# A change to a kernel

A Trainium2 kernel in Tile for eight cores. Each change is traced through the code before it is run; then its result is given, and at the end why.

## The inputs

From the reference program:

~~~python
D_MODEL = 1024
BATCH = 1
SEQ = 256
DEPTH = 2
N_MIXERS = 2
N_MOBA_LAYERS = (DEPTH + 1) // 2
N_DIFF_LAYERS = DEPTH // 2
MOBA_HEAD_DIM = 64
MOBA_HEADS = D_MODEL // MOBA_HEAD_DIM
MOBA_BLOCK = 256
MOBA_TOPK = 3
MOBA_Q_CHUNK = 16
DIFF_HEAD_DIM = 64
DIFF_HEADS = D_MODEL // (2 * DIFF_HEAD_DIM)
DIFF_Q_BLOCK = 128
D_FF = 4 * D_MODEL
ROPE_THETA = 500000.0
MOBA_ROT = MOBA_HEAD_DIM // 4
DIFF_ROT = DIFF_HEAD_DIM // 4
DEEPNORM_ALPHA = (2.0 * DEPTH) ** 0.25
DEEPNORM_BETA = (8.0 * DEPTH) ** -0.25
LN_EPS = 1e-5
SUBLN_EPS = 1e-5
ADA_SCALE = 0.1
NEG_INF = -1e30
kernel_name = "moba_diffattn_deepnorm_adaln_hybrid"
_drawn_inputs = setup_float32
def setup_float32(seed: int = 0) -> dict:
    key = jax.random.key(0)
    ks = jax.random.split(key, 20)
    D = D_MODEL
    nrm = lambda k, shape: jax.random.normal(k, shape, dtype=jnp.float32)
    in_col_scale = jnp.concatenate([jnp.ones((2 * D,), jnp.float32),
                                    jnp.full((D,), DEEPNORM_BETA, jnp.float32)])
    return {
        "x": nrm(ks[0], (BATCH, SEQ, D)),
        "c": nrm(ks[1], (BATCH, D)),
        "moba_w_in": nrm(ks[2], (N_MOBA_LAYERS, D, 3 * D)) * D ** -0.5 * in_col_scale,
        "moba_w_out": nrm(ks[3], (N_MOBA_LAYERS, D, D)) * D ** -0.5 * DEEPNORM_BETA,
        "diff_w_in": nrm(ks[4], (N_DIFF_LAYERS, D, 3 * D)) * D ** -0.5 * in_col_scale,
        "diff_w_out": nrm(ks[5], (N_DIFF_LAYERS, D, D)) * D ** -0.5 * DEEPNORM_BETA,
        "diff_lam_q1": nrm(ks[6], (N_DIFF_LAYERS, DIFF_HEAD_DIM)) * 0.1,
        "diff_lam_k1": nrm(ks[7], (N_DIFF_LAYERS, DIFF_HEAD_DIM)) * 0.1,
        "diff_lam_q2": nrm(ks[8], (N_DIFF_LAYERS, DIFF_HEAD_DIM)) * 0.1,
        "diff_lam_k2": nrm(ks[9], (N_DIFF_LAYERS, DIFF_HEAD_DIM)) * 0.1,
        "diff_subln_g": 1.0 + 0.02 * nrm(ks[10], (N_DIFF_LAYERS, 2 * DIFF_HEAD_DIM)),
        "ada_w": nrm(ks[11], (DEPTH, D, 6 * D)) * D ** -0.5 * ADA_SCALE,
        "ada_b": 0.02 * nrm(ks[12], (DEPTH, 6 * D)),
        "ln_g": 1.0 + 0.02 * nrm(ks[13], (DEPTH, 2, D)),
        "ln_b": 0.02 * nrm(ks[14], (DEPTH, 2, D)),
        "mlp_w_up": nrm(ks[15], (DEPTH, D, D_FF)) * D ** -0.5,
        "mlp_w_down": nrm(ks[16], (DEPTH, D_FF, D)) * D_FF ** -0.5 * DEEPNORM_BETA,
    }
def setup_float32(seed=0):
    import zlib
    import numpy as np
    out = dict(_drawn_inputs(seed))
    spreads = {}
    factors = {'diff_lam_q1': 200.0, 'diff_lam_k1': 3.524, 'diff_lam_k2': 200.0, 'diff_subln_g': 22.343}
    for name, (base, spread) in spreads.items():
        noise = np.random.default_rng([zlib.crc32(name.encode()), seed]).standard_normal(out[name].shape)
        drawn = base * np.exp(spread * noise) if base else spread * noise
        out[name] = __import__('jax').numpy.asarray(drawn.astype(out[name].dtype))
    for name, factor in factors.items():
        out[name] = (out[name] * factor).astype(out[name].dtype)
    return out
def setup_inputs():
    return {k: jnp.asarray(v).astype(jnp.bfloat16) for k, v in setup_float32(0).items()}
~~~

## The kernel

This version passes the check below.

~~~python
import math
import numpy as np
import ml_dtypes
import concourse.bass as bass
from concourse import mybir
BF = mybir.dt.bfloat16
F32 = mybir.dt.float32
AF = mybir.ActivationFunctionType
OP = mybir.AluOpType
AX = mybir.AxisListType
D, SEQ, NC = 1024, 256, 8
ALPHA = 4.0 ** 0.25
EPS = 1e-5
LAM_INIT = 0.8 - 0.6 * math.exp(-0.3)
ALL8 = ("core_a", "core_b", "hbm")
def input_shard_spec():
    return {
        "c": (None, ALL8),
        "ada_w": (None, ALL8, None),
        "moba_w_out": (None, ALL8, None),
        "diff_w_out": (None, ALL8, None),
        "mlp_w_up": (None, None, ALL8),
        "mlp_w_down": (None, ALL8, None),
    }
def _consts():
    p = np.arange(128)
    r = p % 64
    ident = np.eye(128, dtype=np.float32)
    rot = np.zeros((128, 128), np.float32)
    for m in range(128):
        if r[m] < 8:
            rot[m + 8, m] = 1.0
        elif r[m] < 16:
            rot[m - 8, m] = 1.0
    tri = np.where(np.arange(128)[None, :] <= p[:, None], 0.0, -1e30).astype(np.float32)
    zero = np.zeros((128, 128), np.float32)
    mask = np.concatenate([zero, tri], 1)
    pos = np.arange(SEQ, dtype=np.float32)
    inv = (500000.0 ** (-np.arange(0, 16, 2, dtype=np.float32) / 16)).astype(np.float32)
    ang = pos[None, :] * inv[:, None]
    cos, sin = np.cos(ang), np.sin(ang)
    c = np.ones((128, SEQ), np.float32)
    s = np.zeros((128, SEQ), np.float32)
    for m in range(128):
        if r[m] < 16:
            c[m] = cos[r[m] % 8]
            s[m] = -sin[r[m]] if r[m] < 8 else sin[r[m] - 8]
    tab = np.concatenate([c[:, :128], s[:, :128], c[:, 128:], s[:, 128:]], 1)
    small = np.concatenate([ident, rot, mask], 1).astype(ml_dtypes.bfloat16)
    return small, tab.astype(ml_dtypes.bfloat16)
def kernel(tc, ins, outs):
    nc = tc.nc
    out = outs[0]
    small_np, tab_np = _consts()
    small_d = nc.inline_tensor(small_np, name="k_small")
    tab_d = nc.inline_tensor(tab_np, name="k_tab")
    group = [list(range(NC))]
    SYNC = mybir.DependencyInfo(mybir.DependencyClass.Sync, mybir.DependencyReason.DATA)
    V, S, PE, G = nc.vector, nc.scalar, nc.tensor, nc.gpsimd
    import contextlib
    ctx = contextlib.ExitStack()
    with ctx:
        wp = ctx.enter_context(tc.sbuf_pool(name="wp", bufs=1))
        pp = ctx.enter_context(tc.psum_pool(name="pp", bufs=7))
        pw = ctx.enter_context(tc.psum_pool(name="pw", bufs=1))
        ctx.enter_context(tc.manual_schedule())
        def sb(shape, dt, name, tag=None):
            return wp.tile(shape, dt, name=name, tag=tag or name)
        def ps(shape=(128, 512), dt=F32):
            return pp.tile(list(shape), dt, name="ps", tag="ps")
        warm_in = sb([128, 512], BF, "warm_in")
        V.memset(warm_in[:], 1.0)
        warm_out = pw.tile([128, 512], F32, name="warm")
        def warm(n):
            for _ in range(n):
                PE.matmul(warm_out[:], lhsT=warm_in[:, 0:128], rhs=warm_in[:], start=True, stop=True)
        ccol = sb([128, 1], BF, "ccol")
        S.dma_start(out=ccol[:], in_=ins["c"][0, :].rearrange("(p x) -> p x", x=1))
        small = sb([128, 512], BF, "small")
        S.dma_start(out=small[:, 0:256], in_=small_d[:, 0:256])
        S.preload_act_table_set("natural_log_exp_and_others")
        ada_w = ins["ada_w"]
        ADA = [(0, 0, 16), (0, 16, 8), (0, 24, 24), (1, 0, 24), (1, 24, 24)]
        ADN = [n for _, _, n in ADA]
        ada = [sb([128, n * 128], BF, f"ada{i}") for i, n in enumerate(ADN)]
        def load_ada(i, pieces=1):
            l, o, n = ADA[i]
            w = n * 128 // pieces
            return [nc.sync.dma_start(out=ada[i][:, j * w:(j + 1) * w], in_=ada_w[l, :, o * 128 + j * w:o * 128 + (j + 1) * w])
                    for j in range(pieces)]
        load_ada(0, 2)
        pid = nc.sync.partition_id()
        pidv = nc.vector.partition_id()
        wqkv = [sb([128, 8, 384], BF, f"wqkv{l}") for l in range(2)]
        def load_wqkv(l, js, ks=None):
            w = ins["moba_w_in" if l == 0 else "diff_w_in"]
            r = []
            for j in js:
                for k in ks or (0,):
                    kk = slice(k, k + 4) if ks else slice(0, 8)
                    src = w[0, :, bass.ds(pid * 128 + j * 1024, 128)].rearrange("(k p) n -> p k n", p=128)[:, kk, :]
                    r.append(nc.sync.dma_start(out=wqkv[l][:, kk, j * 128:(j + 1) * 128], in_=src))
            return r
        wout = [sb([128, 1024], BF, f"wout{l}") for l in range(2)]
        wup = [sb([128, 8, 512], BF, f"wup{l}") for l in range(2)]
        wdn = [sb([128, 4, 1024], BF, f"wdn{l}") for l in range(2)]
        def load_wout(l):
            w = ins["moba_w_out" if l == 0 else "diff_w_out"]
            return [nc.sync.dma_start(out=wout[l][:], in_=w[0, :, :])]
        def load_wup(l, ks):
            src = ins["mlp_w_up"][l, :, :].rearrange("(k p) n -> p k n", p=128)
            return [nc.sync.dma_start(out=wup[l][:, k:k + 4, :], in_=src[:, k:k + 4, :]) for k in ks]
        def load_wdn(l, ks=(0, 2)):
            src = ins["mlp_w_down"][l, :, :].rearrange("(k p) n -> p k n", p=128)
            return [nc.sync.dma_start(out=wdn[l][:, k:k + 2, :], in_=src[:, k:k + 2, :]) for k in ks]
        xrow = sb([128, 2, 1024], BF, "xrow")
        for i in range(2):
            nc.sync.dma_start(out=xrow[:, i, :], in_=ins["x"][0, i * 128:(i + 1) * 128, :])
        load_wqkv(0, (0,), (0,))
        brow = sb([96, 128], BF, "brow")
        G.dma_start(out=brow[:], in_=ins["ada_b"].rearrange("l (t p) -> (l t) p", p=128))
        lrow = sb([65, 128], BF, "lrow")
        lamr = sb([1, 4, 64], BF, "lamr")
        def load_rows():
            d = nc.sync.dma_start
            r = [d(out=lrow[0:32, :], in_=ins["ln_g"].rearrange("l i (t p) -> (l i t) p", p=128)),
                 d(out=lrow[32:64, :], in_=ins["ln_b"].rearrange("l i (t p) -> (l i t) p", p=128)),
                 d(out=lrow[64:65, :], in_=ins["diff_subln_g"][:, :])]
            for j, nm in enumerate(["diff_lam_q1", "diff_lam_k1", "diff_lam_q2", "diff_lam_k2"]):
                r.append(d(out=lamr[:, j, :], in_=ins[nm][:, :]))
            return r
        tab = sb([128, 512], BF, "tab")
        ident = small[:, 0:128]
        rot = small[:, 128:256]
        mask = (small[:, 384:512], small[:, 256:512])
        modE = [sb([128, 8, n], F32, f"modE{i}") for i, n in enumerate(ADN)]
        modM = [sb([128, n], F32, f"modM{i}") for i, n in enumerate(ADN)]
        yE = [[sb([128, 8, 128], BF, f"yE{i}{t}") for t in range(2)] for i in range(4)]
        hE = [[sb([128, 1024], BF, f"hE{i}{t}") for t in range(2)] for i in range(3)]
        fE = [sb([128, 1024], BF, f"fE{t}") for t in range(2)]
        shared = modE + sum(yE, []) + sum(hE, []) + fE
        onesr = sb([128, 128], BF, "onesr")
        V.memset(onesr[:], 1.0 / 128)
        one1 = sb([1, 128], F32, "one1")
        V.memset(one1[:], 1.0)
        epsT = sb([128, 1], F32, "epsT")
        V.memset(epsT[:], EPS)
        onesd = sb([128, 128], BF, "onesd")
        V.memset(onesd[:], 1.0 / 1024)
        with tc.collective(replica_groups=group, shared_outs=[t[:] for t in shared], sems=len(shared)) as cc:
            semof = dict(zip([id(t) for t in shared], cc.sems))
            def exchange(dst, src, **pat):
                s = semof[id(dst)]
                inc = cc.remote_dma_broadcast_einops(dst[:], src, remote_sem=s, **pat)
                trig = cc.last_trigger
                cc.wait_inc(s, inc, acquire=[dst[:]])
                return trig
            def gather(dst, src):
                return exchange(dst, src, repeat="R p f -> S p R f")
            def after(insts, trig):
                for i in insts:
                    tc.add_manual_dep(i.ins, trig.ins.name, SYNC, reason="load behind exchange")
            cT = sb([128, 1], BF, "cT")
            def gemv_mm(i, acc):
                for t in range(ADN[i]):
                    m = PE.matmul(acc[:, t:t + 1], lhsT=ada[i][:, t * 128:(t + 1) * 128], rhs=cT[:], start=True, stop=True)
                return m
            def gemv_send(i, acc, copy=V.tensor_copy):
                last = copy(modM[i][:], acc[:, 0:ADN[i]])
                gather(modE[i], modM[i][:])
                return last
            vecT = sb([128, 161], F32, "vecT")
            vec1 = sb([128, 96], F32, "vec1")
            md = [sb([128, n], F32, f"md{i}") for i, n in enumerate(ADN)]
            def mod_sum(i):
                V.tensor_reduce(md[i][:], modE[i][:].rearrange("p r n -> p n r"), AX.X, OP.add)
                o = ADA[i][0] * 48 + ADA[i][1]
                V.tensor_tensor(md[i][:], md[i][:], vec1[:, o:o + ADN[i]], OP.add)
            gateT = [md[1][:, 0:8]] + [md[i][:, 16:24] for i in (2, 3, 4)]
            lnT = vecT[:, 96:160].rearrange("p (b l i t) -> p b l i t", b=2, l=2, i=2)
            lnA = sb([128, 64], F32, "lnA")
            fold = [None, None, None, (lnT[:, 0, 1, 1, :], lnT[:, 1, 1, 1, :])]
            def fold_vec(i, e=V):
                l, n = i // 2, i % 2
                m = md[i + 2]
                a, b = sb([128, 8], F32, f"fa{i}"), sb([128, 8], F32, f"fb{i}")
                e.tensor_tensor(a[:], m[:, 8:16], lnT[:, 0, l, n, :], OP.mult)
                e.tensor_tensor(b[:], m[:, 8:16], lnT[:, 1, l, n, :], OP.mult)
                e.tensor_tensor(b[:], b[:], m[:, 0:8], OP.add)
                fold[i] = (a[:], b[:])
            def close_sum(i, t):
                pz = ps()
                for k in range(8):
                    PE.matmul(pz[:, 0:128], lhsT=ident, rhs=yE[i][t][:, k, :], start=(k == 0), stop=(k == 7))
                return pz
            resid = [None, None]
            def bc(x):
                return x.rearrange("p (c x) -> p c x", x=1).broadcast_to([128, 8, 16])
            def bp(x):
                return x.rearrange("p (x q) -> p x q", x=1).broadcast_to([128, 8, 16])
            def cp(x):
                return x.rearrange("p (c q) -> p c q", c=8)
            class Own:
                pass
            def close_z(i, t, pz):
                q = Own()
                q.f = lambda name, n=128, dt=F32: sb([128, n], dt, f"{name}{i}{t}", f"{name}{t}")
                q.zz = sb([128, 8, 2, 16], BF, f"zz{i}{t}", f"zz{t}")
                q.z = q.zz[:, :, 0, :]
                V.tensor_tensor(q.z, cp(pz[:, 0:128]), cp(resid[t]), OP.add)
                V.tensor_tensor(q.zz[:, :, 1, :], q.z, q.z, OP.mult)
                q.zA = q.f("zA")
                G.tensor_tensor(cp(q.zA[:]), q.z, bc(fold[i][0]), OP.mult)
                return q
            def close_stats(i, t, q):
                q.p = ps()
                for c in range(8):
                    PE.matmul(q.p[:, 0:32], lhsT=onesd[:], rhs=q.zz[:, c].rearrange("p a b -> p (a b)"), start=(c == 0), stop=(c == 7))
            def close_n(i, t, q, e):
                m, nv, w = q.f("m", 16), q.f("nv", 16), q.f("w")
                q.m, q.nv = m, nv
                V.tensor_copy(m[:], q.p[:, 0:16])
                V.tensor_tensor(nv[:], q.p[:, 0:16], m[:], OP.mult)
                V.tensor_tensor(nv[:], nv[:], q.p[:, 16:32], OP.subtract)
                S.activation(nv[:], nv[:], AF.Ln, bias=epsT[:], scale=-1.0)
                S.activation(nv[:], nv[:], AF.Exp, scale=-0.5)
                e.tensor_tensor(cp(w[:]), bc(fold[i][0]), bp(m[:]), OP.mult)
                e.tensor_tensor(q.zA[:], q.zA[:], w[:], OP.subtract)
            def close_mul(q):
                V.tensor_tensor(cp(q.zA[:]), cp(q.zA[:]), bp(q.nv[:]), OP.mult)
            def close_h(i, t, q):
                hS = q.f("hS", 128, BF)
                last = V.tensor_tensor(cp(hS[:]), cp(q.zA[:]), bc(fold[i][1]), OP.add)
                if i == 3:
                    pt = ps([128, 1024], BF)
                    PE.transpose(pt[:, 0:128], hS[:], ident)
                    oS = q.f("oS", 128, BF)
                    last = S.copy(oS[:], pt[:, 0:128])
                    exchange(fE[t], oS[:], repeat="R (o p) f -> S (R p) (o f)", sizes={"o": 8, "p": 16})
                elif i == 1:
                    exchange(hE[i][t], hS[:], repeat="R f (o p) -> S f (o R p)", sizes={"o": 8, "p": 16})
                else:
                    exchange(hE[i][t], hS[:], repeat="R f x -> S f (R x)")
                return last
            def residual(i, t, q, e=G):
                xn = q.f("xn")
                e.tensor_tensor(cp(xn[:]), q.z, bp(q.m[:]), OP.subtract)
                e.tensor_tensor(cp(xn[:]), cp(xn[:]), bp(q.nv[:]), OP.mult)
                e.tensor_tensor(cp(xn[:]), cp(xn[:]), bc(lnA[:, i * 8:i * 8 + 8]), OP.mult)
                e.tensor_tensor(cp(xn[:]), cp(xn[:]), bc(lnA[:, 32 + i * 8:40 + i * 8]), OP.add)
                resid[t] = xn[:]
            def y_send(i, t, y):
                exchange(yE[i][t], y[:].rearrange("p s c q -> p s (c q)"), rearrange="R p S f -> S p R f")
            def h_of(i, t):
                if i == 1:
                    return lambda k: hE[i][t][:, k * 128:(k + 1) * 128]
                v = hE[i][t][:].rearrange("p (r c q) -> p r c q", r=8, c=8)
                return lambda k: v[:, :, k, :]
            def y_evac(i, y, c, n, p, act):
                if act:
                    for x in range(n):
                        last = S.activation(y[:, :, c + x, :], p[:, x * 128:(x + 1) * 128].rearrange("p (s q) -> p s q", s=8),
                                            AF.Copy, scale=gateT[i][:, c + x:c + x + 1])
                    return last
                g = gateT[i][:, c:c + n].rearrange("p (c x) -> p c x", x=1).broadcast_to([128, n, 128])
                return V.tensor_tensor(y[:, :, c:c + n, :].rearrange("p s c q -> p c s q"),
                                       p[:, 0:n * 128].rearrange("p (c s q) -> p c s q", c=n, s=8),
                                       g.rearrange("p c (s q) -> p c s q", s=8), OP.mult)
            def y_tile(i, t):
                return sb([128, 8, 8, 16], BF, f"y{i}{t}", f"y{t}")
            TB = [[tab[:, t * 256 + j * 128:t * 256 + (j + 1) * 128].rearrange("p (o b) -> p o b", o=1).broadcast_to([128, 2, 128])
                   for j in range(2)] for t in range(2)]
            class Att:
                pass
            def qk_main(l, h, at, j):
                if j == 0:
                    at.p = ps()
                ks = order if l == 0 else range(8)
                for k in ks:
                    PE.matmul(at.p[:, j * 128:(j + 1) * 128], lhsT=wqkv[l][:, k, j * 128:(j + 1) * 128], rhs=h(k),
                              start=(j == 0 and k == ks[0]), stop=(j == 1 and k == ks[7]))
            def v_main(l, h, at):
                at.pv = ps()[:, 0:128]
                for k in range(8):
                    PE.matmul(at.pv, lhsT=h(k), rhs=wqkv[l][:, k, 256:384], start=(k == 0), stop=(k == 7))
            def qk_copy(l, t, at):
                at.qk = sb([128, 256], BF, f"qk{l}{t}", f"qk{t}")
                S.activation(at.qk[:, 0:128], at.p[:, 0:128], AF.Copy, scale=0.125)
                S.copy(at.qk[:, 128:256], at.p[:, 128:256])
            def v_copy(l, t, at):
                at.v = sb([128, 128], BF, f"v{l}{t}")
                S.copy(at.v[:], at.pv)
            def rope_mm(at):
                at.pr = ps()
                PE.matmul(at.pr[:, 0:256], lhsT=rot, rhs=at.qk[:], start=True, stop=True)
            def rope_dve(l, t, at):
                t1 = sb([128, 256], BF, f"rt1{l}{t}", f"rt1{t}")
                t2 = sb([128, 256], BF, f"rt2{l}{t}", f"rt2{t}")
                at.r = sb([128, 256], BF, f"qkr{l}{t}", f"qkr{t}")
                two = lambda x: x.rearrange("p (a b) -> p a b", a=2)
                V.tensor_tensor(two(t1[:]), two(at.qk[:]), TB[t][0], OP.mult)
                V.tensor_tensor(two(t2[:]), two(at.pr[:, 0:256]), TB[t][1], OP.mult)
                V.tensor_tensor(at.r[:], t1[:], t2[:], OP.add)
            def mask_mm(t, at):
                at.s = [ps(), ps()]
                for h in range(2):
                    PE.matmul(at.s[h][:, 0:128 * (t + 1)], lhsT=ident, rhs=mask[t], start=True, stop=False)
            def scores(t, at, ats):
                n = t + 1
                for h in range(2):
                    hp = slice(h * 64, h * 64 + 64)
                    for j in range(n):
                        PE.matmul(at.s[h][:, j * 128:(j + 1) * 128], lhsT=at.r[hp, 0:128], rhs=ats[j].r[hp, 128:256],
                                  start=False, stop=(j == n - 1))
            def rowmax(l, t, at):
                at.nm = [sb([128, 1], F32, f"nm{l}{t}{h}") for h in range(2)]
                for h in range(2):
                    V.tensor_reduce(at.nm[h][:], at.s[h][:, 0:128 * (t + 1)], AX.X, OP.max, negate=True)
            def exps(l, t, at):
                w = 128 * (t + 1)
                at.P = [sb([128, w], BF, f"P{l}{t}{h}", f"P{t}{h}") for h in range(2)]
                at.rs = [sb([128, 1], F32, f"rs{l}{t}{h}") for h in range(2)]
                for h in range(2):
                    S.activation(at.P[h][:], at.s[h][:, 0:w], AF.Exp, bias=at.nm[h][:],
                                 accum_out=at.rs[h][:])
            def diags(l, t, at, e=V):
                at.dg = []
                for h in range(2):
                    ri = sb([128, 1], F32, f"ri{l}{t}{h}")
                    V.reciprocal(ri[:], at.rs[h][:])
                    dg = sb([128, 128], BF, f"dg{l}{t}{h}", f"dg{t}{h}")
                    if l == 0:
                        e.tensor_scalar(dg[:], ident, ri[:], None, OP.mult)
                    else:
                        e.tensor_scalar(dg[:], ident, ri[:], lamT[:, 5 + h:6 + h], OP.mult, OP.mult)
                    at.dg.append(dg)
            def transp(l, t, at):
                n = t + 1
                at.t = [ps() for _ in range(2 if l == 0 else n)]
                for h in range(2):
                    for j in range(n):
                        a = at.P[h][:, j * 128:(j + 1) * 128]
                        if l == 0:
                            PE.matmul(at.t[h][:, j * 128:(j + 1) * 128], lhsT=a, rhs=at.dg[h][:], start=True, stop=True)
                        else:
                            PE.matmul(at.t[j][:, 0:128], lhsT=a, rhs=at.dg[h][:], start=(h == 0), stop=(h == 1))
            def t_copy(l, t, at):
                w = 128 * (t + 1) if l == 0 else 128
                at.pT = [sb([128, w], BF, f"pT{l}{t}{x}", f"pT{t}{x}") for x in range(len(at.t))]
                first = V.tensor_copy(at.pT[0][:], at.t[0][:, 0:w])
                if len(at.t) > 1:
                    S.copy(at.pT[1][:], at.t[1][:, 0:w])
                return first
            def pv(l, t, at, ats):
                n = t + 1
                at.o = ps()
                if l == 0:
                    for h in range(2):
                        hp = slice(h * 64, h * 64 + 64)
                        for j in range(n):
                            PE.matmul(at.o[hp, 0:128], lhsT=ats[j].v[:, hp], rhs=at.pT[h][:, j * 128:(j + 1) * 128],
                                      start=(j == 0), stop=(j == n - 1))
                else:
                    for j in range(n):
                        PE.matmul(at.o[:, 0:128], lhsT=ats[j].v[:], rhs=at.pT[j][:], start=(j == 0), stop=(j == n - 1))
            def o_sq(t, at):
                osq = sb([128, 128], BF, f"osq{t}")
                S.activation(osq[:], at.o[:, 0:128], AF.Square)
                at.pm = ps()
                PE.matmul(at.pm[:, 0:128], lhsT=onesr[:], rhs=osq[:], start=True, stop=True)
            def o_root(t, at):
                at.rr = sb([128, 128], F32, f"rr{t}")
                S.activation(at.rr[:], at.pm[:, 0:128], AF.Ln, bias=lamT[:, 7:8])
                S.activation(at.rr[:], at.rr[:], AF.Exp, scale=-0.5)
            def o_fin(l, t, at):
                oT = sb([128, 128], BF, f"oT{l}{t}")
                if l == 0:
                    V.tensor_copy(oT[:], at.o[:, 0:128])
                else:
                    V.scalar_tensor_tensor(oT[:], at.o[:, 0:128], subg[:], at.rr[:], OP.mult, OP.mult)
                at.oT = oT
            def oproj(l, t, at):
                at.y = []
                for c, n in ((0, 3), (3, 3), (6, 2)):
                    p = ps()
                    for x in range(n):
                        PE.matmul(p[:, x * 128:(x + 1) * 128], lhsT=wout[l][:, (c + x) * 128:(c + x + 1) * 128], rhs=at.oT[:],
                                  start=True, stop=True)
                    at.y.append((c, n, p))
            def oproj_out(l, t, at, mid=lambda: None):
                y = y_tile(2 * l, t)
                c, n, p = at.y[1]
                y_evac(2 * l, y, c, 2, p, True)
                y_evac(2 * l, y, *at.y[0], False)
                mid()
                y_evac(2 * l, y, c + 2, 1, p[:, 256:384], True)
                last = y_evac(2 * l, y, *at.y[2], False)
                y_send(2 * l, t, y)
                return last
            def up(l, t, h, pu, ms):
                for m in ms:
                    for k in range(8):
                        PE.matmul(pu[m // 2][:, m % 2 * 128:(m % 2 + 1) * 128], lhsT=wup[l][:, k, m * 128:(m + 1) * 128],
                                  rhs=h(k), start=(m % 2 == 0 and k == 0), stop=(m % 2 == 1 and k == 7))
            def relu_sq(l, t, pu):
                a = sb([128, 512], BF, f"act{l}{t}", f"act{t}")
                rl = sb([128, 256], F32, f"rl{l}{t}", f"rl{t}")
                S.activation(rl[:], pu[0][:, 0:256], AF.Relu)
                S.activation(a[:, 0:256], rl[:], AF.Square)
                rl2 = sb([128, 256], F32, f"rm{l}{t}", f"rm{t}")
                V.tensor_scalar(rl2[:], pu[1][:, 0:256], 0.0, None, OP.max)
                V.tensor_tensor(a[:, 256:512], rl2[:], rl2[:], OP.mult)
                return a
            DOWN = ((0, 2, False), (2, 2, True), (4, 2, False), (6, 1, True), (7, 1, False))
            def down(l, t, a, y, js):
                for c, n, act in DOWN[js]:
                    pd = ps()
                    for x in range(n):
                        for k in range(4):
                            PE.matmul(pd[:, x * 128:(x + 1) * 128], lhsT=wdn[l][:, k, (c + x) * 128:(c + x + 1) * 128],
                                      rhs=a[:, k * 128:(k + 1) * 128], start=(k == 0), stop=(k == 3))
                    last = y_evac(2 * l + 1, y, c, n, pd, act)
                return last
            warm(7)
            cx = sb([128, 1], F32, "cx")
            S.activation(cx[:], ccol[:], AF.Exp, scale=-1.0)
            V.tensor_scalar(cx[:], cx[:], 1.0, None, OP.add)
            V.reciprocal(cx[:], cx[:])
            V.tensor_tensor(cT[:], cx[:], ccol[:], OP.mult)
            pt = ps([128, 1024], BF)
            PE.transpose(pt[:, 0:96], brow[:], ident[0:96, 0:96])
            V.tensor_copy(vecT[:, 0:96], pt[:, 0:96])
            three = lambda x: x.rearrange("p (a b) -> p a b", b=24)
            G.tensor_copy(three(vec1[:])[:, :, 0:8], three(vecT[:, 0:96])[:, :, 0:8])
            G.tensor_scalar(three(vec1[:])[:, :, 8:24], three(vecT[:, 0:96])[:, :, 8:24], 1.0, None, OP.add)
            acc0 = ps()
            m0 = gemv_mm(0, acc0)
            first = load_wqkv(0, (0,), (4,)) + load_wqkv(0, (1,))
            first.append(nc.sync.dma_start(out=tab[:], in_=tab_d[:, :]))
            first.append(nc.sync.dma_start(out=small[:, 256:512], in_=small_d[:, 256:512]))
            first += load_wqkv(0, (2,)) + load_ada(1) + load_wout(0)
            after(first, m0)
            gemv_send(0, acc0)
            warm(2)
            px = [ps([128, 1024], BF) for _ in range(3)]
            order = (0, 1, 2, 3, 5, 6, 4, 7)
            def xt(k):
                b, o = (0, k) if k < 4 else (1, 0) if k == 4 else (2, k - 5)
                return px[b][:, o * 256:(o + 1) * 256]
            for i in range(2):
                for k in order:
                    PE.transpose(xt(k)[:, i * 128:(i + 1) * 128], xrow[:, i, k * 128:(k + 1) * 128], ident)
            mod_sum(0)
            warm(1)
            hT = sb([128, 8, 256], BF, "hT")
            for k in order:
                if k > 4:
                    S.activation(hT[:, k, :], xt(k), AF.Identity, bias=md[0][:, k:k + 1], scale=md[0][:, 8 + k:9 + k])
                else:
                    V.tensor_scalar(hT[:, k, :], xt(k), md[0][:, 8 + k:9 + k], md[0][:, k:k + 1], OP.mult, OP.add)
            xO = sb([128, 2, 128], F32, "xO")
            for t in range(2):
                for b, (k, n) in enumerate(((0, 4), (4, 1), (5, 3))):
                    V.tensor_scalar(cp(xO[:, t, :])[:, k:k + n, :],
                                    px[b][:, 0:n * 256].rearrange("p (k i q) -> p k i q", k=n, i=2)[:, :, t, bass.ds(pidv * 16, 16)],
                                    ALPHA, None, OP.mult)
                resid[t] = xO[:, t, :]
            h0 = [lambda k, t=t: hT[:, k, t * 128:(t + 1) * 128] for t in range(2)]
            lamT = sb([128, 8], F32, "lamT")
            subg = sb([128, 1], F32, "subg")
            A, B = Att(), Att()
            for j in range(2):
                qk_main(0, h0[0], A, j)
                qk_main(0, h0[1], B, j)
            def lam_rest():
                lamp = sb([1, 2, 64], F32, "lamp")
                lams = sb([1, 2], F32, "lams")
                V.tensor_tensor(lamp[:, 0, :], lamr[:, 0, :], lamr[:, 1, :], OP.mult)
                V.tensor_tensor(lamp[:, 1, :], lamr[:, 2, :], lamr[:, 3, :], OP.mult)
                V.tensor_reduce(lams[:], lamp[:], AX.X, OP.add)
                S.activation(lams[:], lams[:], AF.Exp)
                acc = ps()
                PE.matmul(acc[:, 0:2], lhsT=one1[:], rhs=lams[:], start=True, stop=True)
                V.tensor_copy(lamT[:, 0:2], acc[:, 0:2])
                V.tensor_tensor(lamT[:, 2:3], lamT[:, 0:1], lamT[:, 1:2], OP.subtract)
                V.tensor_scalar(lamT[:, 2:3], lamT[:, 2:3], LAM_INIT, None, OP.add)
                V.tensor_scalar(lamT[:, 3:4], lamT[:, 2:3], -1.0, None, OP.mult)
                V.scalar_tensor_tensor(lamT[:, 4:5], lamT[:, 2:3], 1.0, lamT[:, 3:4], OP.max, OP.max)
                V.reciprocal(lamT[:, 5:6], lamT[:, 4:5])
                G.tensor_tensor(lamT[:, 6:7], lamT[:, 3:4], lamT[:, 5:6], OP.mult)
                G.tensor_tensor(lamT[:, 7:8], lamT[:, 5:6], lamT[:, 5:6], OP.mult)
                G.tensor_scalar(lamT[:, 7:8], lamT[:, 7:8], EPS, None, OP.mult)
                V.tensor_scalar(subg[:], vecT[:, 160:161], 1.0 - LAM_INIT, None, OP.mult)
            qk_copy(0, 0, A)
            rope_mm(A)
            mask_mm(0, A)
            rope_dve(0, 0, A)
            qk_copy(0, 1, B)
            rope_mm(B)
            scores(0, A, [A])
            acc = ps()
            gemv_mm(1, acc)
            after(load_ada(2, 2) + load_rows() + load_wup(0, (0,)), gemv_send(1, acc, S.copy))
            rowmax(0, 0, A)
            exps(0, 0, A)
            rope_dve(0, 1, B)
            v_main(0, h0[0], A)
            v_main(0, h0[1], B)
            mask_mm(1, B)
            scores(1, B, [A, B])
            v_copy(0, 0, A)
            v_copy(0, 1, B)
            diags(0, 0, A)
            warm(1)
            transp(0, 0, A)
            warm(2)
            mod_sum(1)
            rowmax(0, 1, B)
            t_copy(0, 0, A)
            pv(0, 0, A, [A])
            exps(0, 1, B)
            warm(1)
            o_fin(0, 0, A)
            acc = ps()
            gemv_mm(2, acc)
            oproj(0, 0, A)
            diags(0, 1, B)
            transp(0, 1, B)
            after(load_wup(0, (4,)), oproj_out(0, 0, A, lambda: t_copy(0, 1, B)))
            pv(0, 1, B, [A, B])
            gemv_send(2, acc, S.copy)
            warm(1)
            o_fin(0, 1, B)
            oproj(0, 1, B)
            after(load_wdn(0, (0,)), oproj_out(0, 1, B))
            pt = ps([128, 1024], BF)
            PE.transpose(pt[:, 0:65], lrow[:], ident[0:65, 0:65])
            V.tensor_copy(vecT[:, 96:161], pt[:, 0:65])
            G.tensor_scalar(lnA[:], vecT[:, 96:160], ALPHA, None, OP.mult)
            mod_sum(2)
            fold_vec(0, G)
            def close(i, fill, gated):
                pz0 = close_sum(i, 0)
                warm(fill[0])
                q0 = close_z(i, 0, pz0)
                close_stats(i, 0, q0)
                pz1 = close_sum(i, 1)
                warm(fill[1])
                close_n(i, 0, q0, G)
                q1 = close_z(i, 1, pz1)
                close_stats(i, 1, q1)
                close_mul(q0)
                last = close_h(i, 0, q0)
                after(gated[0](), last)
                close_n(i, 1, q1, V)
                warm(fill[2])
                close_mul(q1)
                last = close_h(i, 1, q1)
                after(gated[1](), last)
                if i == 3:
                    return last
                if i < 3:
                    residual(i, 0, q0)
                    residual(i, 1, q1)
            def none():
                return []
            def mlp(i, l, mid, gated):
                h = [h_of(i, t) for t in range(2)]
                pA, pB = [ps(), ps()], [ps(), ps()]
                up(l, 0, h[0], pA, (0, 1, 2, 3))
                aA = relu_sq(l, 0, pA)
                up(l, 1, h[1], pB, (0, 1))
                yA, yB = y_tile(i + 1, 0), y_tile(i + 1, 1)
                down(l, 0, aA, yA, slice(0, 2))
                up(l, 1, h[1], pB, (2, 3))
                aB = relu_sq(l, 1, pB)
                down(l, 0, aA, yA, slice(2, 5))
                y_send(i + 1, 0, yA)
                mid()
                last = down(l, 1, aB, yB, slice(0, 5))
                y_send(i + 1, 1, yB)
                after(gated(), last)
            def mid0():
                lam_rest()
                acc = ps()
                gemv_mm(3, acc)
                gemv_send(3, acc)
            close(0, (2, 2, 4), (none, lambda: load_wdn(0, (2,)) + load_ada(3, 2) + load_wqkv(1, (0, 1))))
            mlp(0, 0, mid0, lambda: load_wqkv(1, (2,)))
            mod_sum(3)
            fold_vec(1, G)
            warm(2)
            close(1, (2, 2, 4), (none, lambda: load_ada(4, 2) + load_wout(1) + load_wup(1, (0, 4)) + load_wdn(1)))
            A, B = Att(), Att()
            h1 = [h_of(1, t) for t in range(2)]
            for j in range(2):
                qk_main(1, h1[0], A, j)
            qk_copy(1, 0, A)
            rope_mm(A)
            mask_mm(0, A)
            rope_dve(1, 0, A)
            for j in range(2):
                qk_main(1, h1[1], B, j)
            scores(0, A, [A])
            rowmax(1, 0, A)
            qk_copy(1, 1, B)
            exps(1, 0, A)
            rope_mm(B)
            mask_mm(1, B)
            v_main(1, h1[0], A)
            rope_dve(1, 1, B)
            v_copy(1, 0, A)
            scores(1, B, [A, B])
            v_main(1, h1[1], B)
            diags(1, 0, A)
            rowmax(1, 1, B)
            transp(1, 0, A)
            warm(2)
            A.pT = [sb([128, 128], BF, "pT100", "pT00")]
            S.copy(A.pT[0][:], A.t[0][:, 0:128])
            pv(1, 0, A, [A])
            exps(1, 1, B)
            acc = ps()
            gemv_mm(4, acc)
            v_copy(1, 1, B)
            o_sq(0, A)
            diags(1, 1, B)
            o_root(0, A)
            warm(1)
            transp(1, 1, B)
            t_copy(1, 1, B)
            o_fin(1, 0, A)
            warm(1)
            pv(1, 1, B, [A, B])
            gemv_send(4, acc)
            oproj(1, 0, A)
            o_sq(1, B)
            o_root(1, B)
            oproj_out(1, 0, A, lambda: o_fin(1, 1, B))
            warm(1)
            oproj(1, 1, B)
            oproj_out(1, 1, B)
            mod_sum(4)
            fold_vec(2, G)
            warm(3)
            close(2, (2, 2, 4), (none, none))
            mlp(2, 1, lambda: None, lambda: [])
            warm(3)
            last = close(3, (0, 0, 0), (none, none))
            for t in range(2):
                o = nc.sync.dma_start(out=out[0, t * 128:(t + 1) * 128, :], in_=fE[t][:])
                if t == 0:
                    after([o], last)
~~~

## The check

Each version is built for the chip and then run in the instruction-level simulator with its race detector on. The run must end, and the outputs must be finite and agree with the reference within bounds. A version can fail by a data race, a semaphore race, a deadlock, NaN or inf, wrong values, a read of memory that it has not written, or a refusal by the build. The simulator fills memory that was never written with NaN and refuses most reads of bytes that still belong to an earlier tile. Tile gives a tile its slot at its first write; tiles of one tag take their slots in the order in which the code first writes them, while other ready work may be reordered; a deadlock over slots is found when the kernel is built.

## Change 1, to the kernel above

~~~diff
--- before.py
+++ after.py
@@ -110,9 +110,9 @@
         def load_wup(l, ks):
             src = ins["mlp_w_up"][l, :, :].rearrange("(k p) n -> p k n", p=128)
             return [nc.sync.dma_start(out=wup[l][:, k:k + 4, :], in_=src[:, k:k + 4, :]) for k in ks]
-        def load_wdn(l, ks=(0, 2)):
+        def load_wdn(l, ks=(0, 2), n=2):
             src = ins["mlp_w_down"][l, :, :].rearrange("(k p) n -> p k n", p=128)
-            return [nc.sync.dma_start(out=wdn[l][:, k:k + 2, :], in_=src[:, k:k + 2, :]) for k in ks]
+            return [nc.sync.dma_start(out=wdn[l][:, k:k + n, :], in_=src[:, k:k + n, :]) for k in ks]
         xrow = sb([128, 2, 1024], BF, "xrow")
         for i in range(2):
             nc.sync.dma_start(out=xrow[:, i, :], in_=ins["x"][0, i * 128:(i + 1) * 128, :])
@@ -120,11 +120,13 @@
         brow = sb([96, 128], BF, "brow")
         G.dma_start(out=brow[:], in_=ins["ada_b"].rearrange("l (t p) -> (l t) p", p=128))
         lrow = sb([65, 128], BF, "lrow")
+        b8 = sb([8, 128], BF, "b8")
         lamr = sb([1, 4, 64], BF, "lamr")
         def load_rows():
             d = nc.sync.dma_start
             r = [d(out=lrow[0:32, :], in_=ins["ln_g"].rearrange("l i (t p) -> (l i t) p", p=128)),
                  d(out=lrow[32:64, :], in_=ins["ln_b"].rearrange("l i (t p) -> (l i t) p", p=128)),
+                 d(out=b8[:], in_=ins["ln_b"][1, 1, :].rearrange("(t p) -> t p", p=128)),
                  d(out=lrow[64:65, :], in_=ins["diff_subln_g"][:, :])]
             for j, nm in enumerate(["diff_lam_q1", "diff_lam_k1", "diff_lam_q2", "diff_lam_k2"]):
                 r.append(d(out=lamr[:, j, :], in_=ins[nm][:, :]))
@@ -143,6 +145,9 @@
         V.memset(onesr[:], 1.0 / 128)
         one1 = sb([1, 128], F32, "one1")
         V.memset(one1[:], 1.0)
+        oneb = sb([1, 128], BF, "oneb")
+        V.memset(oneb[:], 1.0)
+        sel = sb([8, 128], BF, "sel")
         epsT = sb([128, 1], F32, "epsT")
         V.memset(epsT[:], EPS)
         onesd = sb([128, 128], BF, "onesd")
@@ -169,6 +174,8 @@
                 last = copy(modM[i][:], acc[:, 0:ADN[i]])
                 gather(modE[i], modM[i][:])
                 return last
+            V.tensor_copy(sel[:].rearrange("p (c q) -> p c q", c=8),
+                          small[0:8, 0:8].rearrange("p (c x) -> p c x", x=1).broadcast_to([8, 8, 16]))
             vecT = sb([128, 161], F32, "vecT")
             vec1 = sb([128, 96], F32, "vec1")
             md = [sb([128, n], F32, f"md{i}") for i, n in enumerate(ADN)]
@@ -186,8 +193,32 @@
                 a, b = sb([128, 8], F32, f"fa{i}"), sb([128, 8], F32, f"fb{i}")
                 e.tensor_tensor(a[:], m[:, 8:16], lnT[:, 0, l, n, :], OP.mult)
                 e.tensor_tensor(b[:], m[:, 8:16], lnT[:, 1, l, n, :], OP.mult)
-                e.tensor_tensor(b[:], b[:], m[:, 0:8], OP.add)
-                fold[i] = (a[:], b[:])
+                bb = sb([128, 8], BF, f"fbb{i}")
+                e.tensor_tensor(bb[:], b[:], m[:, 0:8], OP.add)
+                fold[i] = (a[:], bb[:])
+            def bias_up(i):
+                l = i // 2
+                pb = ps()
+                for m in range(4):
+                    for k in range(8):
+                        PE.matmul(pb[:, m:m + 1], lhsT=wup[l][:, k, m * 128:(m + 1) * 128], rhs=fold[i][1][:, k:k + 1],
+                                  start=(m == 0 and k == 0), stop=(m == 3 and k == 7))
+                bup[l] = sb([128, 4], F32, f"bup{l}")
+                S.copy(bup[l][:], pb[:, 0:4])
+            def bias_qkv():
+                pb, pr = ps(), ps()
+                for j in range(2):
+                    for k in range(8):
+                        PE.matmul(pb[:, j:j + 1], lhsT=wqkv[1][:, k, j * 128:(j + 1) * 128], rhs=fold[1][1][:, k:k + 1],
+                                  start=(j == 0 and k == 0), stop=(j == 1 and k == 7))
+                for k in range(8):
+                    PE.matmul(pr[0:1, 0:128], lhsT=fold[1][1][:, k:k + 1], rhs=wqkv[1][:, k, 256:384], start=(k == 0), stop=(k == 7))
+                S.activation(bqk[:, 0:1], pb[:, 0:1], AF.Copy, scale=0.125)
+                S.copy(bqk[:, 1:2], pb[:, 1:2])
+                S.copy(bv[:], pr[0:1, 0:128])
+            bup = [None, None]
+            bqk = sb([128, 2], F32, "bqk")
+            bv = sb([1, 128], BF, "bv")
             def close_sum(i, t):
                 pz = ps()
                 for k in range(8):
@@ -226,16 +257,13 @@
                 S.activation(nv[:], nv[:], AF.Exp, scale=-0.5)
                 e.tensor_tensor(cp(w[:]), bc(fold[i][0]), bp(m[:]), OP.mult)
                 e.tensor_tensor(q.zA[:], q.zA[:], w[:], OP.subtract)
-            def close_mul(q):
-                V.tensor_tensor(cp(q.zA[:]), cp(q.zA[:]), bp(q.nv[:]), OP.mult)
             def close_h(i, t, q):
                 hS = q.f("hS", 128, BF)
-                last = V.tensor_tensor(cp(hS[:]), cp(q.zA[:]), bc(fold[i][1]), OP.add)
+                last = V.tensor_tensor(cp(hS[:]), cp(q.zA[:]), bp(q.nv[:]), OP.mult)
                 if i == 3:
-                    pt = ps([128, 1024], BF)
-                    PE.transpose(pt[:, 0:128], hS[:], ident)
+                    PE.matmul(q.po[:, 0:128], lhsT=hS[:], rhs=ident, start=False, stop=True)
                     oS = q.f("oS", 128, BF)
-                    last = S.copy(oS[:], pt[:, 0:128])
+                    last = S.copy(oS[:], q.po[:, 0:128])
                     exchange(fE[t], oS[:], repeat="R (o p) f -> S (R p) (o f)", sizes={"o": 8, "p": 16})
                 elif i == 1:
                     exchange(hE[i][t], hS[:], repeat="R f (o p) -> S f (o R p)", sizes={"o": 8, "p": 16})
@@ -282,11 +310,17 @@
             def v_main(l, h, at):
                 at.pv = ps()[:, 0:128]
                 for k in range(8):
-                    PE.matmul(at.pv, lhsT=h(k), rhs=wqkv[l][:, k, 256:384], start=(k == 0), stop=(k == 7))
+                    PE.matmul(at.pv, lhsT=h(k), rhs=wqkv[l][:, k, 256:384], start=(k == 0), stop=(l == 0 and k == 7))
+                if l:
+                    PE.matmul(at.pv, lhsT=oneb[:], rhs=bv[:], start=False, stop=True)
             def qk_copy(l, t, at):
                 at.qk = sb([128, 256], BF, f"qk{l}{t}", f"qk{t}")
-                S.activation(at.qk[:, 0:128], at.p[:, 0:128], AF.Copy, scale=0.125)
-                S.copy(at.qk[:, 128:256], at.p[:, 128:256])
+                if l == 0:
+                    S.activation(at.qk[:, 0:128], at.p[:, 0:128], AF.Copy, scale=0.125)
+                    S.copy(at.qk[:, 128:256], at.p[:, 128:256])
+                else:
+                    S.activation(at.qk[:, 0:128], at.p[:, 0:128], AF.Identity, bias=bqk[:, 0:1], scale=0.125)
+                    S.activation(at.qk[:, 128:256], at.p[:, 128:256], AF.Identity, bias=bqk[:, 1:2])
             def v_copy(l, t, at):
                 at.v = sb([128, 128], BF, f"v{l}{t}")
                 S.copy(at.v[:], at.pv)
@@ -344,10 +378,10 @@
                             PE.matmul(at.t[h][:, j * 128:(j + 1) * 128], lhsT=a, rhs=at.dg[h][:], start=True, stop=True)
                         else:
                             PE.matmul(at.t[j][:, 0:128], lhsT=a, rhs=at.dg[h][:], start=(h == 0), stop=(h == 1))
-            def t_copy(l, t, at):
+            def t_copy(l, t, at, act=False):
                 w = 128 * (t + 1) if l == 0 else 128
                 at.pT = [sb([128, w], BF, f"pT{l}{t}{x}", f"pT{t}{x}") for x in range(len(at.t))]
-                first = V.tensor_copy(at.pT[0][:], at.t[0][:, 0:w])
+                first = (S.copy if act else V.tensor_copy)(at.pT[0][:], at.t[0][:, 0:w])
                 if len(at.t) > 1:
                     S.copy(at.pT[1][:], at.t[1][:, 0:w])
                 return first
@@ -405,10 +439,13 @@
             def relu_sq(l, t, pu):
                 a = sb([128, 512], BF, f"act{l}{t}", f"act{t}")
                 rl = sb([128, 256], F32, f"rl{l}{t}", f"rl{t}")
-                S.activation(rl[:], pu[0][:, 0:256], AF.Relu)
+                for m in range(2):
+                    S.activation(rl[:, m * 128:(m + 1) * 128], pu[0][:, m * 128:(m + 1) * 128], AF.Relu, bias=bup[l][:, m:m + 1])
                 S.activation(a[:, 0:256], rl[:], AF.Square)
                 rl2 = sb([128, 256], F32, f"rm{l}{t}", f"rm{t}")
-                V.tensor_scalar(rl2[:], pu[1][:, 0:256], 0.0, None, OP.max)
+                for m in range(2):
+                    V.tensor_scalar(rl2[:, m * 128:(m + 1) * 128], pu[1][:, m * 128:(m + 1) * 128], bup[l][:, m + 2:m + 3], 0.0,
+                                    OP.add, OP.max)
                 V.tensor_tensor(a[:, 256:512], rl2[:], rl2[:], OP.mult)
                 return a
             DOWN = ((0, 2, False), (2, 2, True), (4, 2, False), (6, 1, True), (7, 1, False))
@@ -438,7 +475,7 @@
             first = load_wqkv(0, (0,), (4,)) + load_wqkv(0, (1,))
             first.append(nc.sync.dma_start(out=tab[:], in_=tab_d[:, :]))
             first.append(nc.sync.dma_start(out=small[:, 256:512], in_=small_d[:, 256:512]))
-            first += load_wqkv(0, (2,)) + load_ada(1) + load_wout(0)
+            first += load_wqkv(0, (2,)) + load_ada(1) + load_wout(0) + load_wup(0, (0,))
             after(first, m0)
             gemv_send(0, acc0)
             warm(2)
@@ -472,25 +509,30 @@
             for j in range(2):
                 qk_main(0, h0[0], A, j)
                 qk_main(0, h0[1], B, j)
-            def lam_rest():
+            lams = sb([1, 2], F32, "lams")
+            def lam_exp():
                 lamp = sb([1, 2, 64], F32, "lamp")
-                lams = sb([1, 2], F32, "lams")
                 V.tensor_tensor(lamp[:, 0, :], lamr[:, 0, :], lamr[:, 1, :], OP.mult)
                 V.tensor_tensor(lamp[:, 1, :], lamr[:, 2, :], lamr[:, 3, :], OP.mult)
                 V.tensor_reduce(lams[:], lamp[:], AX.X, OP.add)
                 S.activation(lams[:], lams[:], AF.Exp)
-                acc = ps()
-                PE.matmul(acc[:, 0:2], lhsT=one1[:], rhs=lams[:], start=True, stop=True)
-                V.tensor_copy(lamT[:, 0:2], acc[:, 0:2])
-                V.tensor_tensor(lamT[:, 2:3], lamT[:, 0:1], lamT[:, 1:2], OP.subtract)
-                V.tensor_scalar(lamT[:, 2:3], lamT[:, 2:3], LAM_INIT, None, OP.add)
-                V.tensor_scalar(lamT[:, 3:4], lamT[:, 2:3], -1.0, None, OP.mult)
-                V.scalar_tensor_tensor(lamT[:, 4:5], lamT[:, 2:3], 1.0, lamT[:, 3:4], OP.max, OP.max)
+            def lam_mm():
+                at = ps()
+                PE.matmul(at[:, 0:2], lhsT=one1[:], rhs=lams[:], start=True, stop=True)
+                return at
+            def lam_rest(at):
+                S.copy(lamT[:, 0:2], at[:, 0:2])
+                G.tensor_tensor(lamT[:, 2:3], lamT[:, 0:1], lamT[:, 1:2], OP.subtract)
+                G.tensor_scalar(lamT[:, 2:3], lamT[:, 2:3], LAM_INIT, None, OP.add)
+                G.tensor_scalar(lamT[:, 3:4], lamT[:, 2:3], -1.0, None, OP.mult)
+                G.tensor_tensor(lamT[:, 4:5], lamT[:, 2:3], lamT[:, 3:4], OP.max)
+                G.tensor_scalar(lamT[:, 4:5], lamT[:, 4:5], 1.0, None, OP.max)
+                G.tensor_scalar(subg[:], vecT[:, 160:161], 1.0 - LAM_INIT, None, OP.mult)
+            def lam_end():
                 V.reciprocal(lamT[:, 5:6], lamT[:, 4:5])
                 G.tensor_tensor(lamT[:, 6:7], lamT[:, 3:4], lamT[:, 5:6], OP.mult)
                 G.tensor_tensor(lamT[:, 7:8], lamT[:, 5:6], lamT[:, 5:6], OP.mult)
                 G.tensor_scalar(lamT[:, 7:8], lamT[:, 7:8], EPS, None, OP.mult)
-                V.tensor_scalar(subg[:], vecT[:, 160:161], 1.0 - LAM_INIT, None, OP.mult)
             qk_copy(0, 0, A)
             rope_mm(A)
             mask_mm(0, A)
@@ -500,7 +542,7 @@
             scores(0, A, [A])
             acc = ps()
             gemv_mm(1, acc)
-            after(load_ada(2, 2) + load_rows() + load_wup(0, (0,)), gemv_send(1, acc, S.copy))
+            after(load_ada(2, 2) + load_rows() + load_wup(0, (4,)), gemv_send(1, acc, S.copy))
             rowmax(0, 0, A)
             exps(0, 0, A)
             rope_dve(0, 1, B)
@@ -513,33 +555,33 @@
             diags(0, 0, A)
             warm(1)
             transp(0, 0, A)
-            warm(2)
+            warm(1)
+            t_copy(0, 0, A, True)
             mod_sum(1)
             rowmax(0, 1, B)
-            t_copy(0, 0, A)
             pv(0, 0, A, [A])
             exps(0, 1, B)
             warm(1)
             o_fin(0, 0, A)
-            acc = ps()
-            gemv_mm(2, acc)
             oproj(0, 0, A)
             diags(0, 1, B)
             transp(0, 1, B)
-            after(load_wup(0, (4,)), oproj_out(0, 0, A, lambda: t_copy(0, 1, B)))
+            acc = ps()
+            gemv_mm(2, acc)
+            pt = ps([128, 1024], BF)
+            PE.transpose(pt[:, 0:65], lrow[:], ident[0:65, 0:65])
+            oproj_out(0, 0, A, lambda: t_copy(0, 1, B, True))
+            gemv_send(2, acc, S.copy)
+            V.tensor_copy(vecT[:, 96:161], pt[:, 0:65])
             pv(0, 1, B, [A, B])
-            gemv_send(2, acc, S.copy)
             warm(1)
             o_fin(0, 1, B)
             oproj(0, 1, B)
             after(load_wdn(0, (0,)), oproj_out(0, 1, B))
-            pt = ps([128, 1024], BF)
-            PE.transpose(pt[:, 0:65], lrow[:], ident[0:65, 0:65])
-            V.tensor_copy(vecT[:, 96:161], pt[:, 0:65])
             G.tensor_scalar(lnA[:], vecT[:, 96:160], ALPHA, None, OP.mult)
             mod_sum(2)
             fold_vec(0, G)
-            def close(i, fill, gated):
+            def close(i, fill, gated, bias=lambda: None):
                 pz0 = close_sum(i, 0)
                 warm(fill[0])
                 q0 = close_z(i, 0, pz0)
@@ -549,26 +591,32 @@
                 close_n(i, 0, q0, G)
                 q1 = close_z(i, 1, pz1)
                 close_stats(i, 1, q1)
-                close_mul(q0)
+                if i == 3:
+                    for q in (q0, q1):
+                        q.po = ps()
+                        PE.matmul(q.po[:, 0:128], lhsT=sel[:], rhs=b8[:], start=True, stop=False)
                 last = close_h(i, 0, q0)
                 after(gated[0](), last)
                 close_n(i, 1, q1, V)
+                bias()
                 warm(fill[2])
-                close_mul(q1)
                 last = close_h(i, 1, q1)
                 after(gated[1](), last)
                 if i == 3:
                     return last
-                if i < 3:
-                    residual(i, 0, q0)
-                    residual(i, 1, q1)
+                residual(i, 0, q0)
+                residual(i, 1, q1)
             def none():
                 return []
-            def mlp(i, l, mid, gated):
+            def mlp(i, l, mid, gated, lam=False):
                 h = [h_of(i, t) for t in range(2)]
                 pA, pB = [ps(), ps()], [ps(), ps()]
                 up(l, 0, h[0], pA, (0, 1, 2, 3))
+                if lam:
+                    pl = lam_mm()
                 aA = relu_sq(l, 0, pA)
+                if lam:
+                    lam_rest(pl)
                 up(l, 1, h[1], pB, (0, 1))
                 yA, yB = y_tile(i + 1, 0), y_tile(i + 1, 1)
                 down(l, 0, aA, yA, slice(0, 2))
@@ -581,16 +629,18 @@
                 y_send(i + 1, 1, yB)
                 after(gated(), last)
             def mid0():
-                lam_rest()
+                lam_end()
                 acc = ps()
                 gemv_mm(3, acc)
                 gemv_send(3, acc)
-            close(0, (2, 2, 4), (none, lambda: load_wdn(0, (2,)) + load_ada(3, 2) + load_wqkv(1, (0, 1))))
-            mlp(0, 0, mid0, lambda: load_wqkv(1, (2,)))
+            close(0, (0, 1, 2), (lambda: load_wdn(0, (2,), 1), lambda: load_wdn(0, (3,), 1) + load_ada(3, 2) + load_wqkv(1, (0, 1))),
+                  lambda: bias_up(0))
+            lam_exp()
+            mlp(0, 0, mid0, lambda: load_wqkv(1, (2,)), True)
             mod_sum(3)
             fold_vec(1, G)
             warm(2)
-            close(1, (2, 2, 4), (none, lambda: load_ada(4, 2) + load_wout(1) + load_wup(1, (0, 4)) + load_wdn(1)))
+            close(1, (2, 2, 4), (none, lambda: load_ada(4, 2) + load_wout(1) + load_wup(1, (0, 4)) + load_wdn(1)), bias_qkv)
             A, B = Att(), Att()
             h1 = [h_of(1, t) for t in range(2)]
             for j in range(2):
@@ -643,7 +693,7 @@
             mod_sum(4)
             fold_vec(2, G)
             warm(3)
-            close(2, (2, 2, 4), (none, none))
+            close(2, (2, 2, 2), (none, none), lambda: bias_up(2))
             mlp(2, 1, lambda: None, lambda: [])
             warm(3)
             last = close(3, (0, 0, 0), (none, none))
~~~

### Trace

1. The diff, in its order.
 - `load_wdn` takes a width `n`, so the slice is `wdn[l][:, k:k+n, :]`.
 - New SBUF tiles: `b8` [8,128], `oneb` [1,128], `sel` [8,128], `fbb{i}`, `bup{l}`, `bqk`, `bv`. `load_rows` gains the DMA into `b8`.
 - `fold_vec` writes the shift in BF16. `bias_up` and `bias_qkv` push it through the weights, using tag `ps`.
 - `close_mul` goes. `close_h` writes `hS = zA*nv` without a shift. For i = 3 it accumulates into `q.po`.
 - `v_main`, `qk_copy` and `relu_sq` add biases. `t_copy` may run both halves on ScalarE.
 - `load_wup(0,(0,))` and `(4,)` are issued earlier. `lam_rest` is split into four parts.
 - In layer 0, `gemv_mm(2)` and the `lrow` transpose move between `transp(0,1,B)` and `oproj_out(0,0,A)`.
 - `close` gains `bias()`; `mlp` gains `lam`; fills change.

2. `wdn` coverage. Layer 0: `load_wdn(0,(0,))` with n=2 writes blocks 0:2, `(2,),1` writes 2:3 and `(3,),1` writes 3:4. `down` reads k = 0..3, all written. Layer 1: the defaults (0,2) write 0:2 and 2:4. Both `wup` halves also still arrive: k=0 behind `m0`, k=4 behind `gemv_send(1)`. Coverage is whole.

3. The algebra of the up bias. Formerly h = zA·nv + b, so up(h) = Wᵀ(zA·nv) + Wᵀb. `bias_up` forms column m as the sum over k of `wup[l][:, k, m*128:(m+1)*128]`ᵀ times `fold[i][1][:, k:k+1]`. Column k of the fold holds features k·128+p, the same chunk that `h_of(i,t)(k)` supplies. In `relu_sq`, `pu[0]` halves m=0,1 take `bup[:,0]` and `bup[:,1]`; `pu[1]` halves take `m+2`, so 2 and 3. That agrees with `pu[m // 2]` in `up`. `bup[0]` is set in `close(0)` and `bup[1]` by `bias_up(2)` in `close(2)`, each before its `mlp`.

4. Does the accumulation in `pb` lose columns? `start` is set only for m=0,k=0. The Trainium skill's PSUM page says that such a matmul clears the written-bits of the whole bank, after which an unflagged write overwrites where the bit is clear and adds where it is set. Column 1 at k=0 finds a clear bit and overwrites; k=1..7 add; column 3 ends with stop. `bias_qkv` has the same form over two columns, and `pr` is a tile of its own. Sums are right.

5. The qkv bias. q is scaled by 0.125, and `bqk[:,0:1]` is the bias scaled by 0.125; Identity computes scale·in + bias, hence 0.125(p+b). k takes `bqk[:,1:2]` unscaled. RoPE follows, so the bias is rotated as before. For v, `oneb` [1,128] against `bv` [1,128] adds `bv[f]` to every token row; K=1 on both, M=128, N=128, and the stop moves to that matmul for l=1. Layer 0 keeps stop at k=7 and its shift inside `hT`. `wqkv[1]` j=2 is loaded behind `mlp(0)`, before `bias_qkv`, whose matmuls carry a tracked dependency on it.

6. The final output. `sel[c', c*16+q]` equals `ident[c',c]`, from `small[0:8,0:8]`, which the first DMA wrote. With `b8[c,p]` = ln_b[1,1,c·128+p], selᵀ·b8 at row (c,q), column p is that ln_b value. Then `lhsT=hS, rhs=ident` adds hSᵀ, row (c,q), column p. The old transpose gave the same layout with `fold[3][1]` = ln_b already added. `po` is F32, start on the first and stop on the second. `b8` is loaded with the rows long before. Equal.

7. Does K=8 followed by K=128 in one bank collide? The PSUM page names different row tiles of one tiling mode. Here the K=8 tile begins at row 0, inside the array span of the K=128 matmul. For `v_main`, K=128 is followed at once by K=1, also from row 0. The Trainium skill's tensor engine page states that MATMULs start and complete in program order, so the last add lands after the eight.

8. Slots of tag `ps` (7) where layer 0 was reordered. Before `oproj(0,0,A)`: A.t is read by the ScalarE `t_copy`, A.o by `o_fin`, B.s by `rowmax` and `exps`, all written earlier in program. Then first writes: y0, y1, y2, B.t0, B.t1, acc, pt: exactly seven. The eighth is B.o in `pv(0,1,B)`. Before it, in program order, VectorE evacuates y0, ScalarE copies B.t0 and B.t1, and acc and pt are read.
 None of these readers needs B.o: y0 needs `oT` and `md[1]`; `t_copy` needs only B.t. VectorE order is `mod_sum(1)`, `rowmax`, `o_fin`, `diags`, y0; ScalarE order is `t_copy` A, `exps`, y1, `t_copy` B. No cycle.

9. Could PE stall for ever on `gemv_mm(2)` or `lrow`? Both DMAs wait on `gemv_send(1)`'s copy, whose input `gemv_mm(1)` stands far earlier on PE. No loop. `vecT[:,96:161]` is written before `lnA`, `fold_vec(0,G)` and `subg` read it.

10. Slots elsewhere. `close(1)`: pz0, p0, pz1, p1, pb, pr, six. `close(3)`: pz0, p0, pz1, p1, po0, po1, six. `mlp(0)`: pA0, pA1, pl, pB0, two pd, pB1 are seven first writes; the next pd needs one of pA, pl or the earlier pd, read by `relu_sq`, `lam_rest` and `y_evac` before it in program.

11. The lambda path. `lams` is written in `lam_exp`, after `lamr` arrived; `lam_mm` reads it; `S.copy` moves PSUM to `lamT[:,0:2]`, so the GpSimd ops touch SBUF only. max(max(l2,l3),1) equals the former max(max(l2,1),l3). `lam_end` writes columns 5 to 7 in `mid0`, before layer 1's `diags` and `o_root`. Operands are legal for their engines.

12. Residual after dropping `close_mul`: it reads `q.z`, `q.m`, `q.nv` and `lnA`, never `zA` or `fold[i][1]`. The BF16 fold costs one rounding of the shift, while `hS` was already BF16; the added error is of the same size as existing roundings. Exchanges keep their buffers and their semaphores, and the relative order of y and mod sends is unchanged.

13. Weighing. No certain fault was met. The riskiest new access is the eighth `ps` tile, B.o, with seven banks full; it is closed by `y_evac(2 * l, y, *at.y[0], False)` inside `oproj_out`, placed ahead of `pv(0, 1, B, [A, B])`. The forecast is that the version passes, with a small residue for numerical tolerance and for builder rules on the small-K accumulations.

Verdict before the run: it passes the check (chance of passing: 85 in 100).

### Result

The version was refused by the build.

~~~text
AssertionError: tensor_tensor on nc.gpsimd: max with in0 dt.float32, in1 dt.float32 and out dt.float32 has no Pool-engine datapath: with a floating-point out the Pool engine runs only pow, or add, subtract and mult on floating-point inputs (neuron-cc: NCC_IBIR766 "the Pool engine only supports pow/add/subtract/mult for float TensorTensor", or NCC_IXCG966 / NCC_IXCG083 when in0 is a 32- or 64-bit integer); use nc.vector.tensor_tensor
~~~

## Trying a fix

The message refuses a `max` issued as `tensor_tensor` on `nc.gpsimd`, with both inputs and the output in float32. With a floating-point output and floating-point inputs, Pool's two-tensor form runs only pow, add, subtract and mult. `G` is `nc.gpsimd` and `lamT` is F32, so the line is `G.tensor_tensor(lamT[:, 4:5], lamT[:, 2:3], lamT[:, 3:4], OP.max)` in `lam_rest`. The change set it off by splitting VectorE's `scalar_tensor_tensor` into two GpSimd maxima. A repair must supply max(l2, 1, -l2) before `V.reciprocal`. Placing the former VectorE instruction at the head of `lam_end` does that, with its sole reader next, and leaves `lam_rest` off VectorE. The second maximum, a `G.tensor_scalar`, is absorbed too. No other printed GpSimd `tensor_tensor` uses `max`.

~~~diff
--- before.py
+++ after.py
@@ -526,8 +526,7 @@
                 G.tensor_scalar(lamT[:, 2:3], lamT[:, 2:3], LAM_INIT, None, OP.add)
                 G.tensor_scalar(lamT[:, 3:4], lamT[:, 2:3], -1.0, None, OP.mult)
-                G.tensor_tensor(lamT[:, 4:5], lamT[:, 2:3], lamT[:, 3:4], OP.max)
-                G.tensor_scalar(lamT[:, 4:5], lamT[:, 4:5], 1.0, None, OP.max)
                 G.tensor_scalar(subg[:], vecT[:, 160:161], 1.0 - LAM_INIT, None, OP.mult)
             def lam_end():
+                V.scalar_tensor_tensor(lamT[:, 4:5], lamT[:, 2:3], 1.0, lamT[:, 3:4], OP.max, OP.max)
                 V.reciprocal(lamT[:, 5:6], lamT[:, 4:5])
                 G.tensor_tensor(lamT[:, 6:7], lamT[:, 3:4], lamT[:, 5:6], OP.mult)
~~~

The passing kernel already built this exact VectorE instruction, and every remaining GpSimd `tensor_tensor` adds, subtracts or multiplies. The new VectorE read of columns 2 and 3 waits on GpSimd work that depends only on `lam_mm` and the ScalarE copy, both earlier, so no cycle arises. No tile is added and the count of `ps` slots stays. The remaining risk is a second refusal hidden by the first, in the small-K matmuls or the bias operands, or the BF16 shift's rounding. Chance of passing: 85 in 100.

The patched version passed the check.

The run confirms that the patched version builds and passes; it was not run on a chip. The patch cures the fault for the check: the maximum is taken on VectorE, just before `V.reciprocal`. It gives up the part of the change that put the two maxima on GpSimd. Both deleted lines went in one run, so nothing shows whether `G.tensor_scalar` with `OP.max` would have been refused as well.

## Why change 1 failed

The deciding rule is the builder's own: a `tensor_tensor` on the Pool engine is accepted by operation and dtypes together, and a float maximum of two tensors is outside the Pool engine's set. Before the change the rule was not met because the maximum ran on VectorE, and in `lam_rest` GpSimd had only the products for columns 6 and 7.

On a chip. The build refuses this version, so no program exists and nothing reaches a chip.

The trace in hindsight. Step 11 went wrong. It wrote "max(max(l2,l3),1) equals the former max(max(l2,1),l3)" and closed with "Operands are legal for their engines." The value is right, but legality was argued only from memory space, that `S.copy` leaves PSUM so the GpSimd operations touch SBUF. The pairing of operation, dtype and engine was assumed.

The printed code held a hint: the original kept the maximum on `V.scalar_tensor_tensor`, while its GpSimd `tensor_tensor` calls were only mult, add or subtract. The Trainium skill's GPSIMD page names elementwise add, mul and max on a tile as VectorE work, but for speed, so the refusal itself rests on the builder's rule.

Step 13 repeated the error in "No certain fault was met": it ranked the `ps` slots as the riskiest access and overlooked the new operation on GpSimd. The patched version passed with those slots unchanged.

To carry over. When a change moves elementwise arithmetic from VectorE to GpSimd, check each operation code with its dtypes against what the Pool engine supports, as well as its memory space. A float32 `tensor_tensor` with max is refused there.
